# A change to a kernel

A Trainium2 kernel in raw Bass. Each change is traced through the code before it is run; then its result is given, and at the end why.

## The inputs

From the reference program:

~~~python
D_MODEL = 1024
BATCH = 1
SEQ = 512
DEPTH = 1
DEC_BATCH = 1
DEC_SEQ = 64
PAST_LEN = 512
CHUNK = 64
N_META = 16
EPS = 1e-6
ATT_HEADS = 8
ATT_KV_HEADS = 4
ATT_HEAD_DIM = 64
ATT_GROUP = ATT_HEADS // ATT_KV_HEADS
ATT_WIDTH = ATT_HEADS * ATT_HEAD_DIM
ATT_KV_WIDTH = ATT_KV_HEADS * ATT_HEAD_DIM
Q_BLOCK = 128
FORGET_BIAS_INIT = 3.0
HG_HEADS = 4
HG_KEY_DIM = 128
HG_VAL_DIM = 128
HG_KEY_WIDTH = HG_HEADS * HG_KEY_DIM
HG_VAL_WIDTH = HG_HEADS * HG_VAL_DIM
MIX_WIDTH = ATT_WIDTH + HG_VAL_WIDTH
IN_SPLITS = (ATT_WIDTH, ATT_KV_WIDTH, ATT_KV_WIDTH, ATT_HEADS,
             HG_KEY_WIDTH, HG_KEY_WIDTH, HG_VAL_WIDTH, HG_VAL_WIDTH)
IN_OFFSETS = tuple(int(o) for o in np.cumsum((0,) + IN_SPLITS))
IN_WIDTH = IN_OFFSETS[-1]
PEER_HEADS = 8
PEER_N_KEYS = 128
PEER_N_EXPERTS = PEER_N_KEYS * PEER_N_KEYS
PEER_TOPK = 16
PEER_HALF = 128
PEER_QUERY_DIM = 2 * PEER_HALF
PEER_TOKEN_BLOCK = 256
kernel_name = "fox_hgrn2_peer_streaming_step"
def setup_inputs(seed: int = 0) -> dict:
    key = jax.random.key(seed)
    ks = jax.random.split(key, 19)
    f32 = jnp.float32
    def nrm(k, shape, scale):
        return jax.random.normal(k, shape, f32) * scale
    return {
        "x_prompt": nrm(ks[0], (BATCH, SEQ, D_MODEL), 1.0),
        "x_sample": nrm(ks[1], (DEC_BATCH, DEC_SEQ, D_MODEL), 1.0),
        "cache_k": nrm(ks[2], (DEPTH, DEC_BATCH, PAST_LEN, ATT_KV_HEADS, ATT_HEAD_DIM), 1.0),
        "cache_v": nrm(ks[3], (DEPTH, DEC_BATCH, PAST_LEN, ATT_KV_HEADS, ATT_HEAD_DIM), 1.0),
        "cache_logf": jax.nn.log_sigmoid(FORGET_BIAS_INIT + nrm(ks[4], (DEPTH, DEC_BATCH, PAST_LEN, ATT_HEADS), 1.0)),
        "state_hgrn": nrm(ks[5], (DEPTH, DEC_BATCH, HG_HEADS, HG_KEY_DIM, HG_VAL_DIM), 0.5),
        "meta_tokens": nrm(ks[6], (N_META, D_MODEL), 1.0),
        "w_in": nrm(ks[7], (DEPTH, D_MODEL, IN_WIDTH), D_MODEL ** -0.5),
        "b_forget": FORGET_BIAS_INIT + nrm(ks[8], (DEPTH, ATT_HEADS), 0.1),
        "hg_lb_logits": nrm(ks[9], (DEPTH + 1, HG_KEY_WIDTH), 0.5),
        "hg_norm_gain": 1.0 + nrm(ks[10], (DEPTH, HG_VAL_WIDTH), 0.02),
        "w_out": nrm(ks[11], (DEPTH, MIX_WIDTH, D_MODEL), MIX_WIDTH ** -0.5),
        "norm1_gain": 1.0 + nrm(ks[12], (DEPTH, D_MODEL), 0.02),
        "norm2_gain": 1.0 + nrm(ks[13], (DEPTH, D_MODEL), 0.02),
        "peer_w_query": nrm(ks[14], (DEPTH, D_MODEL, PEER_HEADS * PEER_QUERY_DIM), D_MODEL ** -0.5),
        "peer_sub_keys": nrm(ks[15], (DEPTH, PEER_HEADS, 2, PEER_N_KEYS, PEER_HALF), PEER_HALF ** -0.5),
        "peer_expert_u": nrm(ks[16], (DEPTH, PEER_N_EXPERTS, D_MODEL), D_MODEL ** -0.5),
        "peer_expert_v": nrm(ks[17], (DEPTH, PEER_N_EXPERTS, D_MODEL), PEER_HEADS ** -0.5),
        "final_norm_gain": 1.0 + nrm(ks[18], (D_MODEL,), 0.02),
    }
def setup_inputs(seed=0):
    import zlib
    import numpy as np
    out = dict(_drawn_inputs(seed))
    spreads = {}
    factors = {'cache_logf': 10.075, 'hg_norm_gain': 3.152, 'final_norm_gain': 8.407, 'norm2_gain': 3.485}
    for name, (base, spread) in spreads.items():
        noise = np.random.default_rng([zlib.crc32(name.encode()), seed]).standard_normal(out[name].shape)
        drawn = base * np.exp(spread * noise) if base else spread * noise
        out[name] = __import__('jax').numpy.asarray(drawn.astype(out[name].dtype))
    for name, factor in factors.items():
        out[name] = (out[name] * factor).astype(out[name].dtype)
    return out
~~~

## The kernel

This version passes the check below. Parts that the changes do not touch are left out, as marked.

~~~python
from contextlib import ExitStack
import concourse.bass as bass
from concourse import mybir
F32 = mybir.dt.float32
I32 = mybir.dt.int32
U32 = mybir.dt.uint32
ALU = mybir.AluOpType
ACT = mybir.ActivationFunctionType
AX_X = mybir.AxisListType.X
P = 128
D = 1024
DC = D // P
EPS = 1e-6
N_META = 16
N_SAMPLE = 64
SEQ = 512
PAST = 512
TILES = 1 + SEQ // P
# ... lines 19 to 21 left out
HD = 64
HG = 4
HK = 128
HW = HG * HK
# ... lines 26 to 31 left out
PH = 8
NKEY = 128
TOPK = 16
SLOTS = PH * TOPK
GROUP = 16
S_GROUPS = SLOTS // 2 // GROUP
# ... lines 38 to 56 stand in the diff
          y_prompt, y_sample, new_k_prompt, new_v_prompt, new_logf_prompt, new_state_prompt,
          new_k_sample, new_v_sample, new_logf_sample, new_state_sample):
    with ExitStack() as ctx:
        def sb(name, shape, dt=F32):
            return ctx.enter_context(nc.sbuf_tensor(name, shape, dt))
        def sem(name):
            return ctx.enter_context(nc.semaphore(name))
        PA, PB, PC, PD = [ctx.enter_context(nc.psum_tensor(n, [P, D], F32)) for n in ("PA", "PB", "PC", "PD")]
        staged = nc.dram_tensor("staged", (TILES, P, ST_W), F32, kind="Internal").ap()
        x1_dram = nc.dram_tensor("x1_dram", (TILES, P, D), F32, kind="Internal").ap()
# ... lines 67 to 103 stand in the diff
        negmax = small[:, 48:56]
        psums = small[:, 56:64]
        carry = small[0:1, 64:72]
# ... lines 107 to 116 stand in the diff
        tk_idxf = lev[:, 2560:2816].rearrange("p (m k) -> p m k", k=TOPK)
        top_val = lev[:, 2816:2944].rearrange("p (h k) -> p h k", k=TOPK)
# ... lines 119 to 124 left out
        const_in, gain_in, final_gain_in, lb_in, hgain_in = (sem(n) for n in (
# ... lines 126 to 132 left out
        cleared, past_in, act_in, wq_in, x2_in, keys_in = (sem(n) for n in (
# ... lines 134 to 136 left out
        sc_done, sc_max, p_done, pt_done, pt_evac, o_done, att_done = (sem(n) for n in (
            "sc_done", "sc_max", "p_done", "pt_done", "pt_evac", "o_done", "att_done"))
        hg_in, hg_in_evac, lev_ready, lev_exp, lev_mul, ke_done, ke_evac = (sem(n) for n in (
            "hg_in", "hg_in_evac", "lev_ready", "lev_exp", "lev_mul", "ke_done", "ke_evac"))
        gram_done, at_ready, ho_done, ho_evac, st_done, st_new, mix_ready = (sem(n) for n in (
            "gram_done", "at_ready", "ho_done", "ho_evac", "st_done", "st_new", "mix_ready"))
        mixt_done, mixt_evac, out_done, x1_ready, h2_ready, x1_saved, h2t_done, h2t_evac = (sem(n) for n in (
# ... lines 144 to 156 stand in the diff
            past = [(P * b, P) for b in range(PAST // P)]
            return [(0, N_SAMPLE, k_sample, SAMPLE_KEYS, past + [(PAST, N_SAMPLE)]),
                    (META0, N_META, k_prompt, N_META, [(0, N_META)])]
        def value_rows(t, q0, block, n, g):
            cols = slice(HD * g, HD * (g + 1))
# ... lines 162 to 181 left out
        def ends(t):
            return [(0, 0, P, PB)] if t else [(1, 0, N_SAMPLE, PB), (0, META0, N_META, PD)]
        def ends_before(t):
# ... lines 185 to 196 stand in the diff
            sp.dma_start(lb[:, HW:2 * HW], hg_lb_logits[1].partition_broadcast(P)).then_inc(lb_in, 16)
            sp.dma_start(hgain[:, :], hg_norm_gain[0].partition_broadcast(P)).then_inc(hgain_in, 16)
            sp.wait_ge(x_clear, 1)
            sp.dma_start(xt[0:N_SAMPLE, :], x_sample[0]).then_inc(x_in, 16)
            sp.dma_start(xt[META0:META1, :], meta_tokens).then_inc(x_in, 16)
            for c in range(DC):
                sp.dma_start(w_in_sb[:, c, :], w_in[0, c * P:(c + 1) * P, :]).then_inc(w_in_in[c], 16)
            for t in range(TILES):
# ... lines 205 to 210 left out
                for of_sample, of_prompt, at, n in ((new_k_sample, new_k_prompt, SK, KV_W),
                                                    (new_v_sample, new_v_prompt, SV, KV_W),
                                                    (new_logf_sample, new_logf_prompt, SLF, HEADS)):
                    if t:
                        first = N_META + (t - 1) * P
                        sp.dma_start(of_prompt[first:first + P], act[:, at:at + n]).then_inc(stored, 16)
                    else:
                        sp.dma_start(of_sample, act[0:N_SAMPLE, at:at + n]).then_inc(stored, 16)
                        sp.dma_start(of_prompt[0:N_META], act[META0:META1, at:at + n]).then_inc(stored, 16)
# ... lines 220 to 227 stand in the diff
            for par in range(2):
# ... lines 229 to 235 left out
            sp.dma_start(v_pr[0:N_META, 0, :], staged[0, META0:META1, SV:SV + KV_W]).then_inc(past_in, 16)
            for t in range(1, TILES):
                sp.dma_start(v_pr[:, t, :], staged[t, :, SV:SV + KV_W]).then_inc(past_in, 16)
# ... lines 239 to 262 stand in the diff
                    for lo in (0, half):
                        sp.dma_start(idx_all[lo:lo + half, 0:half], idx_new[0:half, lo:lo + half]).then_inc(idx_in, 16)
                        sp.dma_start(gate_all[lo:lo + half, 0:half], gate_new[0:half, lo:lo + half]).then_inc(idx_in, 16)
# ... lines 266 to 279 stand in the diff
                sp.wait_ge(y_ready, t + 1)
                if t:
                    sp.dma_start(y_prompt[0, (t - 1) * P:t * P, :], x1_all[:, t * D:(t + 1) * D]).then_inc(y_saved, 16)
                else:
                    sp.dma_start(y_sample[0], x1_all[0:N_SAMPLE, 0:D]).then_inc(y_saved, 16)
            sp.wait_ge(y_saved, 16 * TILES)
# ... lines 286 to 304 stand in the diff
            def link(ins):
                steps[0] += 1
                ins.then_inc(act_step, 1)
                eng.wait_ge(act_step, steps[0])
            roots = [0]
            def inverse_root(n):
                roots[0] += 1
                eng.wait_ge(square_ready, roots[0])
                link(eng.activation(rstd[:, 0:n], ss[:, 0:n], ACT.Ln))
                eng.activation(rstd[:, 0:n], rstd[:, 0:n], ACT.Exp, scale=-0.5).then_inc(root_ready, 1)
# ... lines 315 to 351 left out
            for t in range(TILES):
# ... lines 353 to 405 left out
                eng.activation(rows_t[:, :], PA[:, :], ACT.Copy).then_inc(mixt_evac, 1)
                inverse_root(1)
                eng.wait_ge(h2t_done, t + 1)
                eng.activation(rows_t[:, :], PA[:, :], ACT.Copy).then_inc(h2t_evac, 1)
# ... lines 410 to 431 stand in the diff
            pe.wait_ge(const_in, 16)
# ... lines 433 to 460 left out
            for t in range(TILES):
# ... lines 462 to 502 left out
                def values(a, q, h):
# ... lines 504 to 507 left out
                    for i, (k0, k) in enumerate(blocks):
                        p0 = D * (a % 2) + k0
# ... lines 510 to 512 left out
                    for i, (k0, k) in enumerate(blocks):
                        at = D * (a % 2) + i * P
# ... lines 515 to 530 left out
                for h in range(HG):
                    cols = slice(h * HK, (h + 1) * HK)
# ... lines 533 to 544 left out
                def grams(h):
                    if h >= 2:
                        pe.wait_ge(at_ready, HG * t + h - 1)
                    psum = (PC, PA)[h % 2]
# ... lines 549 to 577 left out
                for c in range(DC):
                    last = pe.transpose(PA[:, c * P:(c + 1) * P], rows[:, c * P:(c + 1) * P], ident)
# ... lines 580 to 597 stand in the diff
                    for m in range(PH):
                        first = (n * PH + m) * P
# ... lines 600 to 602 left out
                    last.then_inc(pq_done, 1)
                pe.wait_ge(keys_in, 16 * (t + 1))
                pe.wait_ge(x1_ready, t + 1)
                for n, psum in enumerate((PA, PB)):
                    pe.wait_ge(pq_evac, 2 * t + n + 1)
                    for m in range(PH):
                        i = n * PH + m
# ... lines 610 to 626 stand in the diff
            def link(ins):
                steps[0] += 1
                ins.then_inc(dve_step, 1)
                eng.wait_ge(dve_step, steps[0])
            roots = [0]
            def inverse_root(n, width):
                roots[0] += 1
                x, y, z = ss[:, 0:n], rstd[:, 0:n], newton[:, 0:n]
                eng.tensor_scalar(x, x, 1.0 / width, EPS, ALU.mult, ALU.add).then_inc(square_ready, 1)
                eng.wait_ge(root_ready, roots[0])
                link(eng.tensor_tensor(z, y, y, ALU.mult))
                link(eng.tensor_tensor(z, z, x, ALU.mult))
                link(eng.tensor_scalar(z, z, -0.5, 1.5, ALU.mult, ALU.add))
                link(eng.tensor_tensor(y, y, z, ALU.mult))
            def mean_square(src, scratch):
# ... lines 642 to 647 stand in the diff
            eng.tensor_tensor(lb[:, HW:2 * HW], lb[:, HW:2 * HW], act[:, 0:HW], ALU.subtract).then_inc(lb_less, 1)
# ... lines 649 to 662 left out
            for t in range(TILES):
# ... lines 664 to 689 left out
                eng.tensor_tensor(act[:, SHG:SHG + 512], PD[:, 512:1024], w2[:, 1024:1536],
                                  ALU.mult).then_inc(staged_dve, 1)
# ... lines 692 to 694 left out
            eng.wait_ge(cleared, 3)
# ... lines 696 to 701 stand in the diff
                eng.wait_ge(cleared, 6)
                for par in range(2):
                    if t:
                        first = N_META + P * (t - 1)
                        eng.tensor_copy(k_prompt[0:HD, par:HEADS:2, first:first + P], turned).then_inc(k_ready, 1)
                    else:
                        link(eng.tensor_copy(k_sample[0:HD, par:HEADS:2, PAST:SAMPLE_KEYS], turned[:, :, 0:N_SAMPLE]))
                        eng.tensor_copy(k_prompt[0:HD, par:HEADS:2, 0:N_META],
                                        turned[:, :, META0:META1]).then_inc(k_ready, 1)
                for b, (_, _, n, keys, first, _, _) in enumerate(f_blocks(t)):
                    eng.wait_ge(f_done, f_before(t) + b + 1)
                    sums = PC[0:1, :].rearrange("p (h q) -> p h q", h=HEADS)
# ... lines 714 to 719 stand in the diff
                        eng.wait_ge(sc_done, a + 1)
                        psum = (PA, PB)[a % 2]
                        for k0 in ([n - m] if n // 512 == (n - m) // 512 or n <= 512 else [n - m, 512]):
                            k1 = 512 if (n > 512 and k0 < 512) else n
                            j = k0 - (n - m)
                            link(eng.tensor_tensor(psum[0:m, k0:k1], psum[0:m, k0:k1],
                                                   consts[0:m, C_MASK + j:C_MASK + j + k1 - k0], ALU.add))
                        link(eng.tensor_reduce(negmax[0:m, h:h + 1], psum[0:m, 0:n], AX_X, ALU.max))
# ... lines 728 to 738 stand in the diff
                                      psums[0:m, :].unsqueeze(2).to_broadcast([m, HEADS, HD]),
                                      ALU.mult).then_inc(att_done, 1)
                eng.wait_ge(hg_in_evac, 2 * (t + 1))
                sums = w1[:, 0:HW]
# ... lines 743 to 748 stand in the diff
# ... lines 749 to 752 left out
                for _, r0, n, _ in ends(t):
                    eng.tensor_tensor(to_end[:, :, r0:r0 + n],
# ... lines 755 to 760 stand in the diff
# ... lines 761 to 769 left out
                for i, (_, r0, n, _) in enumerate(ends(t)):
# ... lines 771 to 782 stand in the diff
                    eng.wait_ge(at_ready, HG * t + h + 1)
                for i, (which, _, _, psum) in enumerate(ends(t)):
                    eng.wait_ge(ho_done, HG * (t + 1))
                    eng.wait_ge(st_done, ends_before(t) + i + 1)
                    for h in range(HG):
                        s = state[:, which, h * HK:(h + 1) * HK]
# ... lines 789 to 818 stand in the diff
# ... lines 819 to 861 left out
                first = (S_GROUPS + T_GROUPS * (t - 1)) * GROUP
# ... lines 863 to 866 left out
# ... lines 867 to 918 stand in the diff
         ("new_logf_prompt", (N_META + SEQ, HEADS)), ("new_state_prompt", (HG, HK, HK)),
# ... lines 920 to 952 left out
    return tuple(np.asarray(got[n]).reshape(s) for (n, _), s in zip(_OUTS, shapes))
~~~

## The check

Each version is built for the chip and then run in the instruction-level simulator with its race detector on. The run must end, and the outputs must be finite and agree with the reference within bounds. A version can fail by a data race, a semaphore race, a deadlock, NaN or inf, wrong values, a read of memory that it has not written, or a refusal by the build. The simulator fills memory that was never written with NaN and refuses most reads of bytes that still belong to an earlier tile.

## Change 1, to the kernel above

~~~diff
--- before.py
+++ after.py
@@ -38,19 +38,22 @@
 T_GROUPS = SLOTS // GROUP
 GROUPS = S_GROUPS + (TILES - 1) * T_GROUPS
 RING_U = 8
-RING_V = 8
+DVE_SLOTS = [1, 4, 7, 9, 12, 15]
+PE_SLOTS = [j for j in range(GROUP) if j not in DVE_SLOTS]
+ND, NPE = len(DVE_SLOTS), len(PE_SLOTS)
+RING_S = 8
+WO_RING = 5
 LEVELS = [64, 32, 16, 8, 4, 2, 1]
 NL = len(LEVELS)
 NEG = -1e30
+DOTS_START, DOTS_HEAD, DOTS_STEP, DOTS_OUT = 10, 5, 6, 14
 SCALE = HD ** -0.5
 META0 = 64
 META1 = META0 + N_META
 PROMPT_KEYS = N_META + SEQ
 SAMPLE_KEYS = PAST + N_SAMPLE
-C_ID, C_FOLD, C_TRI, C_TRIS, C_MASK, C_LEV = 0, 128, 256, 384, 512, 640
-C_IOTA = C_LEV + (NL + 1) * P
-C_ONE = C_IOTA + TOPK
-C_W = C_ONE + P
+C_ID, C_FOLD, C_TRI, C_TRIS, C_MASK, C_ONE, C_IOTA = 0, 128, 256, 384, 512, 640, 768
+C_LEV = C_IOTA + TOPK
 def build(nc, x_prompt, x_sample, cache_kt, cache_v, cache_logf, state_hgrn, meta_tokens, w_in,
           b_forget, hg_lb_logits, hg_norm_gain, w_out, norm1_gain, norm2_gain, peer_w_query,
           sub_keys_t, peer_expert_u, peer_expert_v, final_norm_gain, constants,
@@ -67,37 +70,40 @@
         h2_dram = nc.dram_tensor("h2_dram", (TILES, P, D), F32, kind="Internal").ap()
         arena = sb("arena", [P, DC * IN_W])
         w_in_sb = arena[:, :].rearrange("p (c n) -> p c n", c=DC)
-        w_out_sb = arena[:, 0:DC * D].rearrange("p (c n) -> p c n", c=DC)
-        w_query_sb = arena[:, DC * D:DC * 3 * D].rearrange("p (c n) -> p c n", c=DC)
-        n_u, n_v = RING_U * D, RING_V * D
-        ring_u = arena[:, 0:n_u].rearrange("p (r n) -> p r n", r=RING_U)
-        ring_v = arena[:, n_u:n_u + n_v].rearrange("p (r n) -> p r n", r=RING_V)
-        h2_all = arena[:, n_u + n_v:n_u + n_v + TILES * D]
-        consts = sb("consts", [P, C_W])
+        w_query_sb = arena[:, 0:DC * 2 * D].rearrange("p (c n) -> p c n", c=DC)
+        ring_u = arena[:, 2 * DC * D:(2 * DC + RING_U) * D].rearrange("p (r n) -> p r n", r=RING_U)
+        ring_s = arena[:, 0:RING_S * D].rearrange("p (r n) -> p r n", r=RING_S)
+        ring_p = arena[:, 0:NPE * D].rearrange("p (r n) -> p r n", r=NPE)
+        ring_d = arena[:, NPE * D:(NPE + ND) * D].rearrange("p (r n) -> p r n", r=ND)
+        consts = sb("consts", [P, C_LEV])
+        level_masks = sb("level_masks", [P, (NL + 1) * P], mybir.dt.bfloat16)
         ident = consts[:, C_ID:C_ID + P]
-        tri_tile = [consts[:, C_TRIS:C_TRIS + P]] + [consts[:, C_TRI:C_TRI + P]] * (TILES - 1)
-        xt = sb("xt", [P, D])
         act = sb("act", [P, ST_W])
         keys_t = act[:, 0:2 * PH * NKEY]
         gain = sb("gain", [P, D])
         hgain = sb("hgain", [P, HW])
         idx_all = sb("idx_all", [P, GROUPS * GROUP], I32)
         gate_all = sb("gate_all", [P, GROUPS * GROUP])
+        dots_all = sb("dots_all", [P, GROUPS * GROUP])
+        h2 = sb("h2", [P, D])
         rows = sb("rows", [P, D])
         rows_t = sb("rows_t", [P, D])
         w1 = sb("w1", [P, 2048])
         w2 = sb("w2", [P, 2048])
+        xt = rows_t
+        xm = w2[:, D:2 * D]
         k_pr = sb("k_pr", [P, HEADS * PROMPT_KEYS])
         k_prompt = k_pr[:, :].rearrange("p (h k) -> p h k", h=HEADS)
         rows_t2 = [k_pr[:, 0:D], k_pr[:, D:2 * D]]
         lb = k_pr[:, 2 * D:2 * D + 2 * HW]
         lev = sb("lev", [P, TILES * D])
         k_sample = lev[:, 0:HEADS * SAMPLE_KEYS].rearrange("p (h k) -> p h k", h=HEADS)
+        w_out_sb = lev[:, :].rearrange("p (r n) -> p r n", r=WO_RING)
         x1_all = lev[:, :]
         qa = sb("qa", [P, D])
         v_pr = sb("v_pr", [P, TILES, KV_W])
         state = sb("state", [P, 2, HW])
-        small = sb("small", [P, 172])
+        small = sb("small", [P, 124])
         ss, rstd = small[:, 0:4], small[:, 4:8]
         b_fg = small[:, 8:16]
         fg_u, fg_a, fg_e, fg_l = (small[:, 16 + 8 * i:24 + 8 * i] for i in range(4))
@@ -107,10 +113,7 @@
         e_end = small[:, 72:80]
         cache_lf = small[:, 80:112]
         gsum = small[:, 112:120]
-        dots = small[:, 120:136]
-        wgt = small[:, 136:152]
-        acts = small[:, 152:168]
-        newton = small[:, 168:172]
+        newton = small[:, 120:124]
         tk_left = lev[:, 0:2048].rearrange("p (m n) -> p m n", n=NKEY)
         tk_val = lev[:, 2048:2304].rearrange("p (m k) -> p m k", k=TOPK)
         tk_idx = lev[:, 2304:2560].bitcast(U32).rearrange("p (m k) -> p m k", k=TOPK)
@@ -144,13 +147,18 @@
             "mixt_done", "mixt_evac", "out_done", "x1_ready", "h2_ready", "x1_saved", "h2t_done", "h2t_evac"))
         pq_done, pq_evac, ps_done, ps_read, less_max, gate_exp, top_done, idx_in = (sem(n) for n in (
             "pq_done", "pq_evac", "ps_done", "ps_read", "less_max", "gate_exp", "top_done", "idx_in"))
-        b_in, u_free, v_free, gelu_done, wgt_done, diag_done, y_done, y_added = (sem(n) for n in (
-            "b_in", "u_free", "v_free", "gelu_done", "wgt_done", "diag_done", "y_done", "y_added"))
+        b_in, u_free, s_free, p_free, d_free, gelu_done, wgt_done, diag_done, y_added = (sem(n) for n in (
+            "b_in", "u_free", "s_free", "p_free", "d_free", "gelu_done", "wgt_done", "diag_done", "y_added"))
+        masks_in, masks_ready, h2_copied, h2_doubled, wo_used, y_done = (sem(n) for n in (
+            "masks_in", "masks_ready", "h2_copied", "h2_doubled", "wo_used", "y_done"))
         y_ready, y_saved, state_saved = (sem(n) for n in ("y_ready", "y_saved", "state_saved"))
         square_ready, root_ready = sem("square_ready"), sem("root_ready")
         w_in_in = [sem(f"w_in_in{c}") for c in range(DC)]
         u_in = [sem(f"u_in{i}") for i in range(RING_U)]
-        v_in = [sem(f"v_in{i}") for i in range(RING_V)]
+        s_in = [sem(f"s_in{i}") for i in range(RING_S)]
+        p_in = [sem(f"p_in{i}") for i in range(NPE)]
+        d_in = [sem(f"d_in{i}") for i in range(ND)]
+        wo_in = [sem(f"wo_in{i}") for i in range(WO_RING)]
         def problems(t):
             if t:
                 return [(0, P, k_prompt, N_META + P * t, [(0, N_META)] + [(N_META + P * b, P) for b in range(t)])]
@@ -185,12 +193,16 @@
             return sum(len(ends(i)) for i in range(t))
         def stores_by(t):
             return 16 * (7 + 4 * t)
+        def columns_of(t):
+            first = (S_GROUPS + T_GROUPS * (t - 1)) * GROUP
+            return range(first, first + SLOTS) if t else range(SLOTS // 2)
         def halves(ap, n, m):
             return ap.rearrange("p (a two m) -> p a two m", two=2, m=m)
         block = ctx.enter_context(nc.Block())
         @block.sync
         def _(sp):
-            sp.dma_start(consts[:, :], constants).then_inc(const_in, 16)
+            sp.dma_start(consts[:, :], constants[:, 0:C_LEV]).then_inc(const_in, 16)
+            sp.dma_start(w1[:, 0:(NL + 1) * P], constants[:, C_LEV:C_LEV + (NL + 1) * P]).then_inc(masks_in, 16)
             sp.dma_start(gain[:, :], norm1_gain[0].partition_broadcast(P)).then_inc(gain_in, 16)
             sp.dma_start(b_fg, b_forget[0].partition_broadcast(P)).then_inc(lb_in, 16)
             sp.dma_start(lb[:, 0:HW], hg_lb_logits[0].partition_broadcast(P)).then_inc(lb_in, 16)
@@ -220,8 +232,6 @@
             sp.wait_ge(proj_done, 6 * TILES)
             sp.dma_start(gain[:, :], norm2_gain[0].partition_broadcast(P)).then_inc(gain_in, 16)
             for c in range(DC):
-                sp.dma_start(w_out_sb[:, c, :], w_out[0, c * P:(c + 1) * P, :]).then_inc(wq_in, 16)
-            for c in range(DC):
                 sp.dma_start(w_query_sb[:, c, :], peer_w_query[0, c * P:(c + 1) * P, :]).then_inc(wq_in, 16)
             sp.wait_ge(stored, stores_by(TILES - 1))
             sp.wait_ge(cleared, 6)
@@ -239,24 +249,34 @@
             for t in range(TILES):
                 if t:
                     sp.wait_ge(ps_done, t)
-                    sp.wait_ge(x1_saved, 32 * t)
                 sp.dma_start(act[:, :], staged[t]).then_inc(act_in, 16)
-                if t:
-                    sp.dma_start(xt[:, :], x_prompt[0, (t - 1) * P:t * P, :]).then_inc(x2_in, 16)
+                sp.wait_ge(at_ready, HG * (t + 1))
+                if t:
+                    sp.dma_start(xm, x_prompt[0, (t - 1) * P:t * P, :]).then_inc(x2_in, 16)
                 else:
-                    sp.dma_start(xt[0:N_SAMPLE, :], x_sample[0]).then_inc(x2_in, 16)
-                    sp.dma_start(xt[META0:META1, :], meta_tokens).then_inc(x2_in, 16)
+                    sp.dma_start(xm[0:N_SAMPLE, :], x_sample[0]).then_inc(x2_in, 16)
+                    sp.dma_start(xm[META0:META1, :], meta_tokens).then_inc(x2_in, 16)
+                def load_w_out(c):
+                    slot = c % WO_RING
+                    sp.dma_start(w_out_sb[:, slot, :], w_out[0, c * P:(c + 1) * P, :]).then_inc(wo_in[slot], 16)
+                sp.wait_ge(ho_done, HG * (t + 1))
+                for c in range(WO_RING):
+                    load_w_out(c)
                 sp.wait_ge(mix_ready, t + 1)
                 sp.wait_ge(st_done, ends_before(t + 1))
                 sp.dma_start(keys_t, sub_keys_t).then_inc(keys_in, 16)
+                for c in range(WO_RING, DC):
+                    sp.wait_ge(wo_used, DC * t + c - WO_RING + 1)
+                    load_w_out(c)
                 if t == 0:
                     sp.wait_ge(st_new, 1)
                     sp.dma_start(new_state_sample.rearrange("h k v -> k h v"),
                                  state[:, 1, :].rearrange("p (h v) -> p h v", h=HG)).then_inc(state_saved, 16)
                 sp.wait_ge(x1_ready, t + 1)
-                sp.dma_start(x1_dram[t], xt[:, :]).then_inc(x1_saved, 16)
-                sp.wait_ge(h2_ready, t + 1)
-                sp.dma_start(h2_dram[t], rows[:, :]).then_inc(x1_saved, 16)
+                sp.dma_start(x1_dram[t], xm).then_inc(x1_saved, 16)
+                if t == 0:
+                    sp.wait_ge(h2_copied, 1)
+                    sp.dma_start(h2[N_SAMPLE:P, :], rows[0:N_SAMPLE, :]).then_inc(h2_doubled, 16)
                 if t == 0:
                     sp.wait_ge(top_done, 1)
                     half = SLOTS // 2
@@ -266,14 +286,10 @@
             sp.wait_ge(st_new, ends_before(TILES))
             sp.dma_start(new_state_prompt.rearrange("h k v -> k h v"),
                          state[:, 0, :].rearrange("p (h v) -> p h v", h=HG)).then_inc(state_saved, 16)
-            sp.wait_ge(pq_done, 2 * TILES)
-            sp.wait_ge(x1_saved, 32 * TILES)
+            sp.wait_ge(h2_copied, TILES)
             sp.dma_start(rows[:, :], final_norm_gain.partition_broadcast(P)).then_inc(final_gain_in, 16)
-            for t in range(1, TILES):
-                sp.dma_start(h2_all[:, t * D:(t + 1) * D], h2_dram[t]).then_inc(b_in, 16)
-            for lo in (0, N_SAMPLE):
-                sp.dma_start(h2_all[lo:lo + N_SAMPLE, 0:D], h2_dram[0, 0:N_SAMPLE]).then_inc(b_in, 16)
             sp.wait_ge(top_done, TILES)
+            sp.wait_ge(x1_saved, 16 * TILES)
             for t in range(TILES):
                 sp.dma_start(x1_all[:, t * D:(t + 1) * D], x1_dram[t]).then_inc(b_in, 16)
             for t in range(TILES):
@@ -286,19 +302,37 @@
             sp.wait_ge(state_saved, 32)
         @block.gpsimd
         def _(pool):
+            def gather(k, table, slot, free, count, arrived):
+                pool.wait_ge(free, count)
+                pool.indirect_dma_start(slot, None, table[0],
+                                        bass.IndirectOffsetOnAxis(ap=idx_all[:, k:k + 1], axis=0)
+                                        ).then_inc(arrived, 16)
+            def gather_key(k):
+                gather(k, peer_expert_u, ring_u[:, k % RING_U, :], u_free, k + 1, u_in[k % RING_U])
+            last_keys = columns_of(TILES - 1)
+            for t in range(TILES - 1):
+                pool.wait_ge(top_done, t + 1)
+                if t == 0:
+                    pool.wait_ge(idx_in, 64)
+                for k in columns_of(t):
+                    gather_key(k)
             pool.wait_ge(top_done, TILES)
-            pool.wait_ge(idx_in, 64)
-            def gather(k, table, ring, depth, free, arrived):
-                pool.wait_ge(free, k + 1)
-                pool.indirect_dma_start(ring[:, k % depth, :], None, table[0],
-                                        bass.IndirectOffsetOnAxis(ap=idx_all[:, k:k + 1], axis=0)
-                                        ).then_inc(arrived[k % depth], 16)
-            for k in range(GROUP):
-                gather(k, peer_expert_u, ring_u, RING_U, u_free, u_in)
-            for k in range(GROUPS * GROUP):
-                if k + GROUP < GROUPS * GROUP:
-                    gather(k + GROUP, peer_expert_u, ring_u, RING_U, u_free, u_in)
-                gather(k, peer_expert_v, ring_v, RING_V, v_free, v_in)
+            for k in columns_of(0):
+                gather_key(last_keys[k])
+                gather(k, peer_expert_v, ring_s[:, k % RING_S, :], s_free, k + 1, s_in[k % RING_S])
+            pool.wait_ge(s_free, RING_S + len(columns_of(0)))
+            beside = list(last_keys)[len(columns_of(0)):]
+            for n in range(GROUPS - S_GROUPS):
+                for j in range(GROUP):
+                    k = (S_GROUPS + n) * GROUP + j
+                    if n * GROUP + j < len(beside):
+                        gather_key(beside[n * GROUP + j])
+                    if j in DVE_SLOTS:
+                        i = DVE_SLOTS.index(j)
+                        gather(k, peer_expert_v, ring_d[:, i, :], d_free, ND * n + i + 1, d_in[i])
+                    else:
+                        i = PE_SLOTS.index(j)
+                        gather(k, peer_expert_v, ring_p[:, i, :], p_free, NPE * n + i + 1, p_in[i])
         @block.scalar
         def _(eng):
             steps = [0]
@@ -410,22 +444,38 @@
                 for n, psum in enumerate((PC, PD)):
                     eng.wait_ge(pq_done, 2 * t + n + 1)
                     eng.activation(w1[:, D * n:D * (n + 1)], psum[:, :], ACT.Copy).then_inc(pq_evac, 1)
+                if t:
+                    eng.wait_ge(u_free, RING_U + columns_of(t)[0])
+                n = P if t else N_SAMPLE
+                eng.activation(h2[0:n, :], rows[0:n, :], ACT.Copy).then_inc(h2_copied, 1)
                 eng.wait_ge(less_max, t + 1)
                 eng.activation(gate_new, gate_new, ACT.Exp).then_inc(gate_exp, 1)
-            def group(n, base):
-                eng.wait_ge(u_free, n * GROUP + (RING_U + GROUP))
-                eng.activation(acts, dots, ACT.Gelu).then_inc(gelu_done, 1)
-                eng.wait_ge(wgt_done, n + 1)
-                eng.wait_ge(v_free, n * GROUP + RING_V)
-                for j in range(GROUP):
-                    eng.activation(w1[:, j * P:(j + 1) * P], base, ACT.Copy,
-                                   scale=wgt[:, j:j + 1]).then_inc(diag_done, 1)
-            eng.wait_ge(idx_in, 64)
-            with eng.Fori(0, S_GROUPS) as n:
-                group(n, consts[:, C_FOLD:C_FOLD + P])
-            with eng.Fori(S_GROUPS, GROUPS) as n:
-                group(n, ident)
-            for t in range(TILES):
+            last_first = columns_of(TILES - 1)[0]
+            eng.wait_ge(u_free, RING_U + last_first)
+            eng.activation(dots_all[:, 0:last_first], dots_all[:, 0:last_first], ACT.Gelu).then_inc(gelu_done, 1)
+            eng.wait_ge(wgt_done, 1)
+            eng.wait_ge(top_done, TILES)
+            for k in columns_of(0):
+                if k >= GROUP:
+                    eng.wait_ge(s_free, RING_S + k - GROUP + 1)
+                j = k % GROUP
+                eng.activation(w1[:, j * P:(j + 1) * P], consts[:, C_FOLD:C_FOLD + P], ACT.Copy,
+                               scale=dots_all[:, k:k + 1]).then_inc(diag_done, 1)
+            inverse_root(1)
+            eng.wait_ge(s_free, RING_S + len(columns_of(0)))
+            for t in range(1, TILES):
+                if t == TILES - 1:
+                    eng.wait_ge(u_free, RING_U + GROUPS * GROUP)
+                    eng.activation(dots_all[:, last_first:], dots_all[:, last_first:], ACT.Gelu).then_inc(gelu_done, 1)
+                    eng.wait_ge(wgt_done, 2)
+                first = (t - 1) * T_GROUPS
+                with eng.Fori(0, T_GROUPS // 2) as pair:
+                    for half in range(2):
+                        eng.wait_ge(p_free, pair * (2 * NPE) + (first + half) * NPE)
+                        for i, j in enumerate(PE_SLOTS):
+                            at = pair * (2 * GROUP) + ((S_GROUPS + first + half) * GROUP + j)
+                            eng.activation((w1, w2)[half][:, i * P:(i + 1) * P], ident, ACT.Copy,
+                                           scale=dots_all[:, bass.ds(at, 1)]).then_inc(diag_done, 1)
                 inverse_root(1)
         @block.tensor
         def _(pe):
@@ -580,18 +630,22 @@
                 last.then_inc(mixt_done, 1)
                 pe.wait_ge(mixt_evac, t + 1)
                 pe.wait_ge(st_new, ends_before(t + 1))
-                if t == 0:
-                    pe.wait_ge(wq_in, 16 * 2 * DC)
-                for half in range(2):
-                    for c in range(DC):
+                for c in range(DC):
+                    slot = c % WO_RING
+                    per_tile = len(range(slot, DC, WO_RING))
+                    pe.wait_ge(wo_in[slot], 16 * (per_tile * t + c // WO_RING + 1))
+                    for half in range(2):
                         last = pe.matmul(PB[:, half * 512:(half + 1) * 512], rows_t[:, c * P:(c + 1) * P],
-                                         w_out_sb[:, c, half * 512:(half + 1) * 512], start=(c == 0), stop=(c == DC - 1))
-                last.then_inc(out_done, 1)
+                                         w_out_sb[:, slot, half * 512:(half + 1) * 512],
+                                         start=(c == 0), stop=(c == DC - 1))
+                    last.then_inc(wo_used, 1)
                 pe.wait_ge(h2_ready, t + 1)
                 for c in range(DC):
                     last = pe.transpose(PA[:, c * P:(c + 1) * P], rows[:, c * P:(c + 1) * P], ident)
                 last.then_inc(h2t_done, 1)
                 pe.wait_ge(h2t_evac, t + 1)
+                if t == 0:
+                    pe.wait_ge(wq_in, 16 * DC)
                 for n, psum in enumerate((PC, PD)):
                     if n:
                         pe.wait_ge(ho_evac, t + 1)
@@ -610,17 +664,26 @@
                         last = pe.matmul(psum[:, m * NKEY:(m + 1) * NKEY], w1[:, i * P:(i + 1) * P],
                                          keys_t[:, i * NKEY:(i + 1) * NKEY], start=True, stop=True)
                 last.then_inc(ps_done, 1)
+            def weighted(psum, diag, value, first, last):
+                for half in range(2):
+                    ins = pe.matmul(psum[:, half * 512:(half + 1) * 512], diag,
+                                    value[:, half * 512:(half + 1) * 512], start=first, stop=last)
+                return ins
+            n_s = len(columns_of(0))
+            for k in columns_of(0):
+                pe.wait_ge(s_in[k % RING_S], 16 * (k // RING_S + 1))
+                pe.wait_ge(diag_done, k + 1)
+                j = k % GROUP
+                weighted(PC, w1[:, j * P:(j + 1) * P], ring_s[:, k % RING_S, :], k == 0, k == n_s - 1).then_inc(s_free, 1)
             pe.wait_ge(ps_read, TILES)
-            with pe.Fori(0, GROUPS) as n:
-                pe.wait_ge(y_added, n)
-                for j in range(GROUP):
-                    pe.wait_ge(v_in[j % RING_V], n * (16 * GROUP // RING_V) + 16 * (j // RING_V + 1))
-                    pe.wait_ge(diag_done, n * GROUP + (j + 1))
-                    for half in range(2):
-                        last = pe.matmul(PA[:, half * 512:(half + 1) * 512], w1[:, j * P:(j + 1) * P],
-                                         ring_v[:, j % RING_V, half * 512:(half + 1) * 512],
-                                         start=(j == 0), stop=(j == GROUP - 1))
-                    last.then_inc(v_free, 1)
+            with pe.Fori(0, (GROUPS - S_GROUPS) // 2) as pair:
+                for half in range(2):
+                    pe.wait_ge(y_added, pair * 2 + half)
+                    for i in range(NPE):
+                        pe.wait_ge(p_in[i], pair * 32 + 16 * (half + 1))
+                        pe.wait_ge(diag_done, pair * (2 * NPE) + (n_s + half * NPE + i + 1))
+                        weighted((PA, PB)[half], (w1, w2)[half][:, i * P:(i + 1) * P], ring_p[:, i, :],
+                                 i == 0, i == NPE - 1).then_inc(p_free, 1)
         @block.vector
         def _(eng):
             steps = [0]
@@ -642,6 +705,9 @@
                 link(eng.tensor_tensor_reduce(scratch, src, src, 1.0, 0.0, ALU.mult, ALU.add, ss[:, 0:1]))
                 inverse_root(1, D)
             eng.memset(xt[:, :], 0.0).then_inc(x_clear, 1)
+            eng.wait_ge(masks_in, 16)
+            eng.tensor_copy(level_masks[:, :], w1[:, 0:(NL + 1) * P]).then_inc(masks_ready, 1)
+            eng.wait_ge(masks_ready, 1)
             eng.wait_ge(lb_in, 48)
             link(eng.tensor_tensor(act[:, 0:HW], lb[:, 0:HW], lb[:, HW:2 * HW], ALU.max))
             link(eng.tensor_tensor(lb[:, 0:HW], lb[:, 0:HW], act[:, 0:HW], ALU.subtract))
@@ -696,6 +762,25 @@
             for buf, row in ((k_pr, 64), (lev, 64), (qa, 96)):
                 eng.memset(buf[row:row + 1, :], 1.0).then_inc(cleared, 1)
             link(eng.memset(state[:, 0, :], 0.0))
+            eng.sem_inc(u_free, RING_U)
+            taken = [0]
+            def dot(k, out, count):
+                slot = ring_u[:, k % RING_U, :]
+                eng.wait_ge(u_in[k % RING_U], count)
+                eng.scalar_tensor_tensor(out=slot, in0=slot, scalar=1.0, in1=h2[:, :], op0=ALU.mult,
+                                         op1=ALU.mult, accum_out=out).then_inc(u_free, 1)
+            def some_dots(t, share):
+                if t == 0:
+                    return
+                cols = columns_of(t - 1)
+                if taken[0] == cols[0]:
+                    eng.wait_ge(h2_copied, t)
+                    if t == 1:
+                        eng.wait_ge(h2_doubled, 16)
+                until = min(cols[-1] + 1, taken[0] + (share * len(cols)) // SLOTS)
+                for k in range(taken[0], until):
+                    dot(k, dots_all[:, k:k + 1], 16 * (k // RING_U + 1))
+                taken[0] = until
             for t in range(TILES):
                 eng.wait_ge(qk_turned, t + 1)
                 turned = PB[0:HD, 0:KV_HEADS * P].rearrange("p (g q) -> p g q", q=P)
@@ -714,6 +799,7 @@
                     eng.tensor_scalar(keys[96:97, :, first:first + n], sums[:, :, 0:n], -1.0, None,
                                       ALU.mult).then_inc(f_k, 1)
                     eng.tensor_copy(carry, sums[:, :, n - 1]).then_inc(f_k, 1)
+                some_dots(t, DOTS_START)
                 a = heads_before(t)
                 for n_q, (q0, m, _, n, _) in enumerate(problems(t)):
                     for h in range(HEADS):
@@ -728,11 +814,13 @@
                         eng.tensor_scalar(negmax[0:m, h:h + 1], negmax[0:m, h:h + 1], -1.0, None,
                                           ALU.mult).then_inc(sc_max, 1)
                         a += 1
+                        some_dots(t, DOTS_HEAD)
                     eng.wait_ge(p_done, a)
                     link(eng.reciprocal(psums[0:m, :], psums[0:m, :]))
                     eng.wait_ge(o_done, a)
                     if t and n_q == 0:
-                        eng.wait_ge(x1_saved, 32 * t)
+                        eng.wait_ge(h2_copied, t)
+                        eng.wait_ge(h2_doubled, 16)
                         eng.wait_ge(h2t_done, t)
                     eng.tensor_tensor(rows[q0:q0 + m, 0:HW].rearrange("p (h d) -> p h d", d=HD),
                                       PD[0:m, 0:HW].rearrange("p (h d) -> p h d", d=HD),
@@ -743,6 +831,8 @@
                 sums_h = sums.rearrange("p (h q) -> p h q", h=HG)
                 if t == 0:
                     link(eng.memset(lev[:, NL * HW:(NL + 1) * HW], 0.0))
+                if t == 1:
+                    eng.wait_ge(idx_in, 64)
                 for l in range(first_level(t), NL):
                     m = LEVELS[l]
                     out, src = halves(lev[:, l * HW:(l + 1) * HW], HW // (2 * m), m), halves(sums, HW // (2 * m), m)
@@ -755,6 +845,7 @@
                                       sums_h[:, :, r0 + n - 1:r0 + n].to_broadcast([P, HG, n]),
                                       sums_h[:, :, r0:r0 + n], ALU.subtract)
                 eng.tensor_copy(lev[:, (NL + 1) * HW:(NL + 2) * HW], sums).then_inc(lev_ready, 1)
+                some_dots(t, DOTS_STEP)
                 eng.wait_ge(lev_exp, t + 1)
                 queries, keys = w1[:, HW:2 * HW], w1[:, 2 * HW:3 * HW]
                 for l in range(first_level(t), NL):
@@ -771,12 +862,13 @@
                     link(eng.tensor_copy(e_end[:, HG * i:HG * (i + 1)],
                                          from_start.rearrange("p (h q) -> p h q", h=HG)[:, :, r0 + n - 1]))
                 eng.tensor_tensor(from_start, from_start, queries, ALU.mult).then_inc(lev_mul, 1)
+                some_dots(t, DOTS_STEP)
                 for h in range(HG):
                     eng.wait_ge(gram_done, HG * t + h + 1)
                     masked = w2[:, D:2 * D]
                     c0 = first_level(t) * P
                     link(eng.tensor_tensor(masked[:, c0:D], (PC, PA)[h % 2][:, c0:D],
-                                           consts[:, C_LEV + c0:C_LEV + D], ALU.mult))
+                                           level_masks[:, c0:D], ALU.mult))
                     eng.tensor_reduce(w1[:, D + HW + h * P:D + HW + (h + 1) * P],
                                       masked[:, c0:D].rearrange("p (l q) -> p q l", q=P),
                                       AX_X, ALU.add).then_inc(at_ready, 1)
@@ -789,30 +881,33 @@
                         last = eng.scalar_tensor_tensor(out=s, in0=s, scalar=e_end[:, HG * i + h:HG * i + h + 1],
                                                         in1=psum[:, h * HK:(h + 1) * HK], op0=ALU.mult, op1=ALU.add)
                     last.then_inc(st_new, 1)
+                some_dots(t, DOTS_STEP)
                 eng.wait_ge(ho_evac, t + 1)
                 eng.wait_ge(hgain_in, 16)
                 o = w1[:, 0:HW]
                 o_h = o.rearrange("p (h v) -> p h v", h=HG)
-                link(eng.tensor_tensor(w2[:, D:D + HW], o, o, ALU.mult))
-                link(eng.tensor_reduce(ss[:, 0:HG], w2[:, D:D + HW].rearrange("p (h v) -> p h v", h=HG), AX_X, ALU.add))
+                link(eng.tensor_tensor(w2[:, 0:HW], o, o, ALU.mult))
+                link(eng.tensor_reduce(ss[:, 0:HG], w2[:, 0:HW].rearrange("p (h v) -> p h v", h=HG), AX_X, ALU.add))
                 inverse_root(HG, HK)
                 link(eng.tensor_tensor(o_h, o_h, rstd[:, 0:HG].unsqueeze(2).to_broadcast([P, HG, HK]), ALU.mult))
                 link(eng.tensor_tensor(o, o, hgain[:, :], ALU.mult))
                 if t == 0:
                     link(eng.memset(rows[96:P, 0:HW], 0.0))
                 eng.tensor_tensor(rows[:, HW:2 * HW], o, act[:, SHG:SHG + HW], ALU.mult).then_inc(mix_ready, 1)
-                eng.wait_ge(out_done, t + 1)
+                some_dots(t, DOTS_OUT)
+                eng.wait_ge(wo_used, DC * (t + 1))
                 eng.wait_ge(x2_in, 16 * (t + 2))
-                eng.tensor_tensor(xt[:, :], xt[:, :], PB[:, :], ALU.add).then_inc(x1_ready, 1)
+                n = P if t else META1
+                eng.tensor_tensor(xm[0:n, :], xm[0:n, :], PB[0:n, :], ALU.add).then_inc(x1_ready, 1)
                 eng.wait_ge(x1_ready, t + 1)
-                mean_square(xt[:, :], w2[:, 0:D])
+                mean_square(xm, w2[:, 0:D])
                 eng.wait_ge(mixt_done, t + 1)
                 eng.wait_ge(gain_in, 32)
-                eng.scalar_tensor_tensor(out=rows[:, :], in0=xt[:, :], scalar=rstd[:, 0:1], in1=gain[:, :],
+                eng.scalar_tensor_tensor(out=rows[:, :], in0=xm, scalar=rstd[:, 0:1], in1=gain[:, :],
                                          op0=ALU.mult, op1=ALU.mult).then_inc(h2_ready, 1)
+                some_dots(t, SLOTS)
                 eng.wait_ge(ps_done, t + 1)
-                if t == 1:
-                    eng.wait_ge(idx_in, 64)
+                eng.wait_ge(x1_saved, 16 * (t + 1))
                 scores = [(PA, PB)[i // PH][:, (i % PH) * NKEY:(i % PH + 1) * NKEY] for i in range(2 * PH)]
                 def sixteen(values, left, val, idx, read=None):
                     n = len(values)
@@ -867,52 +962,73 @@
                 gates_to = gate_all[:, first:first + SLOTS].rearrange("p (h k) -> p h k", k=TOPK) if t else gates
                 eng.tensor_tensor(gates_to, gates, gsum.unsqueeze(2).to_broadcast([P, PH, TOPK]),
                                   ALU.mult).then_inc(top_done, 1)
-            eng.wait_ge(b_in, 16 * (2 * TILES + 1))
-            eng.wait_ge(final_gain_in, 16)
-            eng.sem_inc(u_free, RING_U)
-            eng.sem_inc(v_free, RING_V)
-            def tile_of(n):
-                return bass.ds(((n + (T_GROUPS - S_GROUPS)) // T_GROUPS) * D, D)
-            def dot(n, j):
-                eng.wait_ge(u_in[j % RING_U], n * (16 * GROUP // RING_U) + 16 * (j // RING_U + 1))
-                slot = ring_u[:, j % RING_U, :]
-                eng.scalar_tensor_tensor(out=slot, in0=slot, scalar=1.0, in1=h2_all[:, tile_of(n)],
-                                         op0=ALU.mult, op1=ALU.mult, accum_out=dots[:, j:j + 1]).then_inc(u_free, 1)
-            def add_values(n):
-                eng.wait_ge(v_free, n * GROUP + (RING_V + GROUP))
-                rows_n = x1_all[:, tile_of(n)]
-                eng.tensor_tensor(rows_n, rows_n, PA[:, :], ALU.add).then_inc(y_added, 1)
-            def weights(n):
-                eng.wait_ge(gelu_done, n + 1)
-                eng.wait_ge(diag_done, n * GROUP)
-                eng.tensor_tensor(wgt, acts, gate_all[:, bass.ds(n * GROUP, GROUP)], ALU.mult).then_inc(wgt_done, 1)
-            for j in range(GROUP):
-                dot(0, j)
-            weights(0)
-            with eng.Fori(1, GROUPS) as n:
-                for j in range(GROUP):
-                    dot(n, j)
-                weights(n)
-                add_values(n - 1)
-            add_values(GROUPS - 1)
-            eng.wait_ge(y_added, GROUPS)
-            for t in range(TILES):
+            eng.wait_ge(pq_done, 2 * TILES)
+            eng.sem_inc(s_free, RING_S)
+            last_first = columns_of(TILES - 1)[0]
+            def weights(n, first, end):
+                eng.wait_ge(gelu_done, n)
+                eng.tensor_tensor(dots_all[:, first:end], dots_all[:, first:end], gate_all[:, first:end],
+                                  ALU.mult).then_inc(wgt_done, 1)
+            def finish(t):
                 x1 = x1_all[:, t * D:(t + 1) * D]
-                mean_square(x1, w2[:, 0:D])
+                mean_square(x1, rows_t[:, :])
                 eng.scalar_tensor_tensor(out=x1, in0=x1, scalar=rstd[:, 0:1], in1=rows[:, :],
                                          op0=ALU.mult, op1=ALU.mult).then_inc(y_ready, 1)
+            weights(1, 0, last_first)
+            n_s = len(columns_of(0))
+            eng.wait_ge(h2_copied, TILES)
+            for k in range(last_first, last_first + n_s):
+                dot(k, dots_all[:, k:k + 1], 16 * (k // RING_U + 1))
+            eng.wait_ge(b_in, 16 * TILES)
+            eng.wait_ge(final_gain_in, 16)
+            eng.wait_ge(s_free, RING_S + n_s)
+            eng.sem_inc(p_free, NPE)
+            eng.sem_inc(d_free, ND)
+            eng.tensor_tensor(x1_all[:, 0:D], x1_all[:, 0:D], PC[:, :], ALU.add).then_inc(y_done, 1)
+            eng.wait_ge(y_done, 1)
+            finish(0)
+            for t in range(1, TILES):
+                x1 = x1_all[:, t * D:(t + 1) * D]
+                first = (t - 1) * T_GROUPS
+                def groups(p0, p1, with_dots):
+                    with eng.Fori(p0, p1) as pair:
+                        for half in range(2):
+                            if with_dots:
+                                for j in range(GROUP):
+                                    k = pair * (2 * GROUP) + (last_first + n_s + half * GROUP + j)
+                                    at = (n_s + half * GROUP + j) // RING_U
+                                    dot(j, dots_all[:, bass.ds(k, 1)],
+                                        pair * (32 * GROUP // RING_U) + 16 * (last_first // RING_U + at + 1))
+                            for i, j in enumerate(DVE_SLOTS):
+                                at = pair * (2 * GROUP) + ((S_GROUPS + first + half) * GROUP + j)
+                                eng.wait_ge(d_in[i], pair * 32 + 16 * (first + half + 1))
+                                eng.wait_ge(d_free, pair * (2 * ND) + (ND * (first + half + 1) + i))
+                                eng.scalar_tensor_tensor(out=x1, in0=ring_d[:, i, :], scalar=dots_all[:, bass.ds(at, 1)],
+                                                         in1=x1, op0=ALU.mult, op1=ALU.add).then_inc(d_free, 1)
+                            eng.wait_ge(d_free, pair * (2 * ND) + ND * (first + half + 2))
+                            eng.wait_ge(p_free, pair * (2 * NPE) + NPE * (first + half + 2))
+                            eng.tensor_tensor(x1, x1, (PA, PB)[half][:, :], ALU.add).then_inc(y_added, 1)
+                            eng.wait_ge(y_added, pair * 2 + (first + half + 1))
+                beside = (len(columns_of(TILES - 1)) - n_s) // (2 * GROUP)
+                if t == 1:
+                    groups(0, beside, True)
+                    groups(beside, T_GROUPS // 2, False)
+                else:
+                    if t == TILES - 1:
+                        weights(2, last_first, GROUPS * GROUP)
+                        eng.wait_ge(wgt_done, 2)
+                    groups(0, T_GROUPS // 2, False)
+                finish(t)
 def constant_columns():
     import numpy as np
     r = np.arange(P)
     s, t = r[:, None], r[None, :]
     upper = (s <= t)
     cols = [s == t, (s % N_SAMPLE == t) & (t < N_SAMPLE), upper, upper & (s // 64 == t // 64),
-            np.where(t <= s, 0.0, NEG)]
+            np.where(t <= s, 0.0, NEG), np.ones((P, P)), np.broadcast_to(np.arange(TOPK)[None, :], (P, TOPK))]
     for m in LEVELS:
         cols.append((s // (2 * m) == t // (2 * m)) & (s // m % 2 == 0) & (t // m % 2 == 1))
     cols.append(s == t)
-    cols.append(np.broadcast_to(np.arange(TOPK)[None, :], (P, TOPK)))
-    cols.append(np.ones((P, P)))
     return np.concatenate([np.asarray(c, np.float32) for c in cols], axis=1)
 _OUTS = [("y_prompt", (1, SEQ, D)), ("y_sample", (1, N_SAMPLE, D)),
          ("new_k_prompt", (N_META + SEQ, KV_W)), ("new_v_prompt", (N_META + SEQ, KV_W)),
~~~

### Trace

1. Hunks in order.
 - Constants: value slots are split into `DVE_SLOTS` (6) and `PE_SLOTS` (10); new column order; `C_W` goes.
 - Buffers: `w_query_sb` moves to arena 0:16D, `ring_u` to 16D:24D; `ring_s`, `ring_p`, `ring_d` lie over the query weights; `level_masks` is bf16; `dots_all`, `h2` are new; `xt = rows_t`, `xm = w2[:, D:2*D]`, `w_out_sb` over `lev`.
 - Semaphores: `s_free`, `p_free`, `d_free`, `wo_used`, `wo_in`, `h2_copied`, `h2_doubled` and others.
 - Sync: masks through `w1`; x into `xm`; `w_out` streamed in five slots; half of h2 duplicated.
 - Pool: keys gathered per tile; values in three rings.
 - Scalar: h2 copy, two Gelu calls, diagonals in `w1`/`w2`.
 - Tensor: `w_out` by slot; sample values in PC, prompt values in PA/PB.
 - Vector: mask copy, `some_dots`, scratch moved to `w2[:, 0:HW]`, new final phase.
 - Host: column order.

2. Space. In fp32 words, `consts` goes 1808 to 784, the masks add 512, `xt` gives 1024 back, `dots_all` adds 576, `h2` 1024, and `small` loses 48. Net +16 words, 64 bytes. Known tensors other than `act` total 49,164 words, 196,656 bytes. If `ST_W` equals the 3080 projection columns, that adds 12,320: 208,976 of about 212,800 bytes. `ST_W` itself is left out. Arena is 8*3080 = 24,640 words; `ring_u` ends at 24,576. `w_out_sb` takes 5*1024 = 5120, exactly `lev`.

3. Constants. Host columns: five of 128, ones at 640, iota at 768, levels at 784, ending at 1808. `constants[:, C_LEV:C_LEV + (NL + 1) * P]` is 784:1808. They match. The 0/1 masks are exact in bf16, and the copy from `w1` waits `masks_in`; `masks_ready` is awaited before vector proceeds.

4. Can `w_out` land on live `lev`? Loads wait `ho_done >= 4(t+1)` after `at_ready`. Vector's `lev` reads precede `at_ready`. Tensor's transposes of `to_end` are in left-out lines, so their place is unseen; nothing printed puts them after the output matmuls. The other end is printed: top-k writes `lev` only after `eng.wait_ge(wo_used, DC * (t + 1))`. Slot counts: slots 0-2 receive two loads per tile, 3-4 one. At t=1, c=5 waits `wo_in[0] >= 16*(2+1+1)=64`, the fourth load. Its load waits `wo_used >= 8+1`, so c=0 has finished with it.

5. `xm`. At t=0 rows 80:128 are not loaded. Is that a read of unwritten memory? Phase one reads `w2[:, 1024:1536]` on all rows, and `masked[:, c0:D]` writes the columns from `c0`, so the printed lines cover it; the stale rows are finite and only rows 0:64 of sample results are used. `x2_in` reaches 32 at t=0 and 48 at t=1, as awaited. The store reads `xm`; vector awaits `x1_saved >= 16*(t+1)` before top-k, and the next tile's work on `w2` follows that.

6. `rows` and `h2`. Scalar's copy at t waits `u_free >= 8 + columns_of(t)[0]` (72 at t=1), so all 64 earlier dots have read `h2`. Vector rewrites `rows` only after `h2_copied >= t`, `h2_doubled >= 16` and `h2t_done >= t`. Does scalar then wait on a vector that waits on scalar? `some_dots(t, SLOTS)` stands before `eng.wait_ge(ps_done, t + 1)`, and needs only gathers released by `top_done >= t`. No cycle.

7. Key ring. Gather k waits `u_free >= k+1`: 8 initial plus dot k-8. Dot 0 waits `u_in[0] >= 16`; dot 447 waits slot 7 at 16*56. In the loop, pair 0, half 0, j=0 is k=512, slot 0, count 16*(56+8+1)=1040, and 512//8+1=65 agrees. Pair 1, half 1, j=15 is k=575, slot 7: 64+16*(56+11+1)=1152=16*72. Correct.

8. Sample values. `s_free` gets 8 from vector after `pq_done >= 10`, so tensor has read all query weights. `diag_done` runs 1..64; diagonal k>=16 waits `s_free >= k-7`, matmul k-16 done. `w1` still holds queries until the key matmuls end; scalar waits `top_done >= 5` first. PC was evacuated by `pq_evac`. Vector reads PC after `s_free >= 72`.

9. Prompt values. Group g: `diag_done >= 64+10g+i+1`, `p_in[i] >= 16(g+1)`. Scalar reuses a diagonal buffer at `p_free >= 10g`, which after the initial 10 means groups through g-2 are consumed. For g=1 this is 10, met by vector's increment, at which time `w2` is idle because `finish` uses `rows_t`. PA/PB writes wait `y_added >= g` and vector's add of group g waits `p_free >= 10(g+2)`, so vector never reads a bank being written. Last group g=31: pair 15, half 1, `y_added >= 31`, diagonals to 384. Correct.

10. Vector accumulation. `d_free` starts at 6; group g, slot i waits 6(g+1)+i, covering every earlier `scalar_tensor_tensor` write of `x1` in the groups, as the chained read needs (the Trainium skill's VectorE page says the pipeline drain does not make a same-engine read safe). Pool's slot wait at n=1, i=0 is 7, the first use done. `y_added >= g+1` precedes the next group.

11. Deadlock in the interleaving? Pool n=0 issues keys 512..519 after the first 64 dots; key 520 waits for dot 512, which vector runs before any `d_in` wait. At n=1, j=1 needs `d_free >= 7`, from group 0, whose gathers are all issued. Key 536 waits for dot 528 in group 1; vector enters it after group 0's add, which needs group 0 of tensor and vector only. Scalar has passed `finish(0)`'s root, whose square vector posts before the loop. The second Gelu waits `u_free >= 584`; vector finishes those dots at t=1. No circle.

12. Final loads. `rows` takes the final gain after `h2_copied >= 5`, later than the transposes. `x1_all` loads after `top_done` and `x1_saved >= 80`; `b_in >= 80` is awaited. Square-root requests match: one per tile, same order.

13. Operands. `dots_all[:, bass.ds(...)]` serves as scale, scalar and accumulator output: fp32 `[P,1]` in SBUF at register offsets. ScalarE takes pointer scales and VectorE pointer scalars; the builder's treatment of register offsets there is not printed. Removed names `tri_tile` and `C_W` appear in no printed remaining line.

14. Weighing. No printed count or reuse fails. The riskiest access is the `w_out` stream over `lev`, closed by the `ho_done` wait before it and the `wo_used` wait after it, with the unseen transposes the residue. The forecast is a pass.

Verdict before the run: it passes the check (chance of passing: 76 in 100).

### Result

The version passed the check.

## Why change 1 passed

A near version deadlocked:

~~~text
DeadlockException: Deadlock detected!
simulate(): machine quiescent with 25 timeline(s) still parked — deadlock:
  core 0 I-12925: parked on SemWait { wait: SyncWait { sync_type: semaphore, id: 178, ant_name: Some("gelu_done"), wait_mode: sem_ge_imm, wait_value: Some(2), wait_reg: None }, receive_overhead_ns: 7 }
  core 0 I-261: parked on SemWait { wait: SyncWait { sync_type: semaphore, id: 188, ant_name: Some("y_ready"), wait_mode: sem_ge_imm, wait_value: Some(2), wait_reg: None }, receive_overhead_ns: 0 }
[cut]
~~~

From that version to this one:

~~~diff
--- before.py
+++ after.py
@@ -1014,6 +1014,8 @@
                     groups(0, beside, True)
                     groups(beside, T_GROUPS // 2, False)
-                    weights(2, last_first, GROUPS * GROUP)
                 else:
+                    if t == TILES - 1:
+                        weights(2, last_first, GROUPS * GROUP)
+                        eng.wait_ge(wgt_done, 2)
                     groups(0, T_GROUPS // 2, False)
                 finish(t)
~~~

One place that breaks, as the near version shows, is the second Gelu, where scalar and vector serve each other in turn. Scalar raises `gelu_done` to 2 only under `if t == TILES - 1:`, after its `inverse_root(1)` calls for tiles 0 to 3. Each call first waits `square_ready`, which vector posts inside `finish(t)`. So vector must not wait for `gelu_done` 2 before `finish(3)`.

The near version called `weights(2, last_first, GROUPS * GROUP)` at t=1, between `groups(beside, T_GROUPS // 2, False)` and `finish(1)`. Vector then waits for the second Gelu while scalar waits for `finish(1)`'s square: a two-engine circle. The message fits. I-12925 is parked on `gelu_done` >= 2, and the only printed wait for that value is vector's in `weights(2, ...)`. I-261 is parked on `y_ready` >= 2, sync's wait for t=1, which `finish(1)` would meet. Scalar's own parked wait is not in the printed part.

Here `if t == TILES - 1:` puts the call after `finish(3)`. Scalar has then passed its tile-3 root and waits only `u_free >= RING_U + GROUPS * GROUP`, 584, which vector's dots at t=1 completed. Vector's `eng.wait_ge(wgt_done, 2)` then orders its weight write before its own reads of `dots_all`; scalar has the same wait before its diagonals. The rule comes from the code; the message, which shows vector's side of the circle, agrees with it, and so does the pass once the call was moved.

On a chip. No chip run of this version is shown, and a pass in the simulator leaves that open.

The trace in hindsight. The forecast was right. Step 11 decided the deadlock question and step 12 added that root requests come "one per tile, same order". Step 11's count is right: 8 + 576 = 584, complete at t=1. For the second Gelu it tested only that call's own `u_free` wait. It never set vector's `gelu_done` wait of 2 against the roots of tiles 1 to 3, the circle that the near version shows, so its reasons close the main risk only in part. Step 11 is loose on one key: key 512 waits `u_free >= 513`, which is dot 504 and not all of the first 64 dots, and the deadlock argument does not depend on it. Step 4 left the transposes of `to_end` open, and step 5 leaned on earlier writes to `w2` that are not printed; the pass settles both for the simulator. It also shows that step 13's register offsets build and that the buffers of step 2 fit, though not what `ST_W` is.

To carry over. When a batched step on one engine is placed inside a per-tile loop on another, list every handshake that the producer must pass before it posts, and check that the consumer's wait comes after it has served all of them.
